# A change to a kernel

A Trainium2 kernel in raw Bass. Each change is traced through the code before it is run; then its result is given, and at the end why.

## The inputs

From the reference program:

~~~python
D_MODEL = 1024
BATCH = 1
SEQ = 512
DEPTH = 1
NSA_HEADS = 16
NSA_KV_GROUPS = 4
NSA_Q_PER_GROUP = NSA_HEADS // NSA_KV_GROUPS
NSA_HEAD_DIM = 64
CMP_BLOCK = 32
CMP_STRIDE = 16
CMP_HIDDEN = 4 * NSA_HEAD_DIM
SEL_BLOCK = 64
SEL_TOPK = 8
WINDOW = 512
Q_BLOCK = 64
SSM_D_INNER = 2 * D_MODEL
SSM_HEAD_DIM = 64
SSM_HEADS = SSM_D_INNER // SSM_HEAD_DIM
SSM_GROUPS = 4
SSM_STATE = 128
SSM_CONV = 4
SSM_CHUNK = 128
FFN_HIDDEN = 2816
FFN_CONV = 3
Q_W = NSA_HEADS * NSA_HEAD_DIM
KV_W = NSA_KV_GROUPS * NSA_HEAD_DIM
NSA_GATE_W = 3 * NSA_HEADS
SSM_BC_W = SSM_GROUPS * SSM_STATE
SSM_XBC_W = SSM_D_INNER + 2 * SSM_BC_W
IN_SIZES = (Q_W, KV_W, KV_W, KV_W, KV_W, KV_W, KV_W, NSA_GATE_W, SSM_D_INNER, SSM_XBC_W, SSM_HEADS, D_MODEL, D_MODEL)
IN_W = Q_W + 6 * KV_W + NSA_GATE_W + SSM_D_INNER + SSM_XBC_W + SSM_HEADS + 2 * D_MODEL
EPS = 1e-6
NEG_INF = -1e30
kernel_name = 'hybrid_nsa_ssd_convglu_block'
~~~

The reference program's inputs, by name, type and shape:

~~~text
x: float32 [1, 512, 1024]
norm1_w: float32 [1, 1024]
w_in: float32 [1, 1024, 9808]
nsa_q_gain: float32 [1, 64]
nsa_k_gain: float32 [1, 3, 64]
cmp_pe_k: float32 [1, 32, 64]
cmp_pe_v: float32 [1, 32, 64]
cmp_wk1: float32 [1, 2048, 256]
cmp_wk2: float32 [1, 256, 64]
cmp_wv1: float32 [1, 2048, 256]
cmp_wv2: float32 [1, 256, 64]
ssm_conv_w: float32 [1, 4, 3072]
ssm_conv_b: float32 [1, 3072]
ssm_dt_bias: float32 [1, 32]
ssm_a_log: float32 [1, 32]
ssm_d: float32 [1, 32]
ssm_norm_w: float32 [1, 2048]
w_proj_a: float32 [1, 1024, 1024]
w_proj_b: float32 [1, 2048, 1024]
w_out: float32 [1, 1024, 1024]
norm2_w: float32 [1, 1024]
ffn_w_up: float32 [1, 1024, 5632]
ffn_conv_w: float32 [1, 3, 5632]
ffn_conv_b: float32 [1, 5632]
ffn_w_down: float32 [1, 2816, 1024]
~~~

## The kernel

This version passes the check below. Parts that the changes do not touch are left out, as marked.

~~~python
from contextlib import ExitStack
import concourse.bass as bass
from concourse import mybir
F32 = mybir.dt.float32
F32R = mybir.dt.float32r
I32 = mybir.dt.int32
ALU = mybir.AluOpType
ACT = mybir.ActivationFunctionType
AX = mybir.AxisListType
ds = bass.ds
P = 128
T = 512
NT = T // P
D = 1024
KD = D // P
G = 4
R = 4
DH = 64
NH = G * R
NC = (T - 32) // 16 + 1
SH = 32
SE = SH // G
SD = 2048
F = 2816
FB = F // P
EPS = 1e-6
NEG = -1e30
C_Q, C_KC, C_VC, C_KS, C_VS, C_KW, C_VW = 0, 1024, 1280, 1536, 1792, 2048, 2304
C_GATE, C_Z, C_X = 2560, 2608, 4656
C_B, C_C = C_X + SD, C_X + SD + 512
C_DT, C_GA, C_GB = 7728, 7760, 8784
CW, CB_, QG, KG = 0, 96, 120, 121
FW01, PEK, PEV = 0, 88, 104
FW2, FBI, N1, N2, SN = 0, 44, 88, 96, 104
PRE_BLOCKS = 9
GROUP_BLOCKS = 14
GATE_BLOCKS = 2 * KD
U_GRP = B_GRP = PRE_BLOCKS
U_GAT = B_GAT = PRE_BLOCKS + G * GROUP_BLOCKS
U_MRG = B_MRG = U_GAT + GATE_BLOCKS - 4
U_OUT, B_OUT = U_MRG + 3 * KD, B_MRG + 2 * KD
U_UP, B_UP = U_OUT + KD, B_OUT + KD
U_DN, B_DN = U_UP + 2 * FB, B_UP + 2 * FB
UNITS = U_DN + 3 * KD
BX, BB, BC, BZ, BF = 0, 4, 5, 6, 10
DVE_GRP = 124
class Count:
    def __init__(self, eng, sem):
        self.eng, self.sem, self.base, self.k, self.i, self.per = eng, sem, 0, 0, None, 0
    def value(self):
        return self.base + self.k if self.i is None else self.i * self.per + (self.base + self.k)
    def done(self, ins):
        ins.then_inc(self.sem, 1)
        self.k += 1
    def fence(self):
        self.eng.wait_ge(self.sem, self.value())
    def loop(self, i, per):
        self.base, self.k, self.i, self.per = self.base + self.k, 0, i, per
    def end(self, trips):
        assert self.k == self.per, (self.k, self.per)
        self.base, self.k, self.i = self.base + trips * self.per, 0, None
def wait_alone(eng, sem, value, passed):
    eng.wait_ge(sem, value)
    eng.sem_inc(passed, 1)
def program(nc, io, out, spill):
    with ExitStack() as ctx:
        def sb(name, shape, dt=F32, c=ctx):
            return c.enter_context(nc.sbuf_tensor(name, shape, dt))
        def bank(name):
            return ctx.enter_context(nc.psum_tensor(name, [P, 512], F32))
        def sem(name):
            return ctx.enter_context(nc.semaphore(name))
# ... lines 73 to 84 left out
        ph1 = ExitStack()
# ... lines 86 to 100 left out
        kcs = sb("kcs", [P, 2, G, 32], F32R, ph1)
# ... lines 102 to 111 left out
        cw2 = [sb(f"cw2_{i}", [P, 2, DH], c=pre) for i in range(2)]
        hid = sb("hid", [P, 4, G * NC], c=pre)
        kv_c = sb("kv_c", [NC, 2, G, DH], c=pre)
        sq_c = sb("sq_c", [NC, G, DH], c=pre)
        kdup = sb("kdup", [NC, G, 2, DH], c=pre)
        pre.close()
        tok = sb("tok", [P, 4, NT, P], c=ph1)
        sq = sb("sq", [P, NT, P], c=ph1)
        ss = sb("ss", [P, 4, 8], c=ph1)
        qs = [sb(f"qs{i}", [P, T], F32R, ph1) for i in range(R)]
        khh = [sb(f"khh{i}", [P, T], F32R, ph1) for i in range(2)]
        kll = [sb(f"kll{i}", [P, T], F32R, ph1) for i in range(2)]
        vcg = sb("vcg", [P, R, DH], c=ph1)
        hbias = [sb(f"hbias{i}", [P, T], c=ph1) for i in range(2)]
        cbias = sb("cbias", [P, NT, R, NC], c=ph1)
        cs = sb("cs", [P, NT, R, 32], c=ph1)
        cstat = sb("cstat", [P, 3, NT * R], c=ph1)
        WID = 1280
        off = {3: 0, 2: 512, 1: 896, 0: 1152}
        negmx = [sb(f"negmx{i}", [P, NT], c=ph1) for i in range(2)]
        rsum = [sb(f"rsum{i}", [P, NT], c=ph1) for i in range(2)]
        pscale = [sb(f"pscale{i}", [P, NT], c=ph1) for i in range(2)]
        offT = [0, 512, 896, 1152]
        junk = sb("junk", [P, T], c=ph1)
        obuf = [sb(f"obuf{i}", [P, T], c=ph1) for i in range(2)]
# ... lines 137 to 141 left out
        piece_c = sb("piece_c", [P, R * T], c=ph1)
        piece_d = sb("piece_d", [P, 3 * T], c=ph1)
        piece_e = sb("piece_e", [P, 9 * T], c=ph1)
        def cols_e(k, n=1):
            return piece_e[:, T * k:T * (k + n)]
# ... lines 147 to 156 left out
        pcT = piece_c[:, 0:T]
# ... lines 158 to 187 left out
        tb = [bank("t0"), bank("t1")]
# ... lines 189 to 195 left out
        t_fill, t_rel = sem("t_fill"), sem("t_rel")
# ... lines 197 to 204 left out
        tokn_ready, gcopy_ready = sem("tokn_ready"), sem("gcopy_ready")
        s_fill, s_rel, c_sub, c_exp, pc_ready = (sem(n) for n in (
            "s_fill", "s_rel", "c_sub", "c_exp", "pc_ready"))
        p_exp, p_ready, pv_done = sem("p_exp"), sem("p_ready"), sem("pv_done")
# ... lines 209 to 217 left out
        yT_hi, yT_lo, xr_loaded = sem("yT_hi_done"), sem("yT_lo_done"), sem("xr_loaded")
        mrg_ready, m_hi, m_lo = sem("mrg_ready"), sem("m_hi"), sem("m_lo")
        x2n_ready = [sem("x2n_ready0"), sem("x2n_ready1")]
        x1_ready, x1_rstd, o_ready = sem("x1_ready"), sem("x1_rstd"), sem("o_ready")
        out_done = [sem("out_done0"), sem("out_done1")]
        silu_u, u_conv, a_ready, a_hi, a_lo = (sem(n) for n in (
            "silu_u", "u_conv", "a_ready", "a_hi", "a_lo"))
        TP, TG = 14, 64
        SG = 1 + 8 * 3 + 1
        T_OUT = TP + TG * G
        T_H2 = T_OUT + KD
        T_DN = T_H2 + KD
        K_TOK, K_BACK, K_CMP, K_XZ, K_BT, K_ST, K_YO, K_Y = 0, 4, 14, 44, 52, 54, 57, 60
        K_UNIT = [10, 16, 20, 24, 28, 32, 36, 40]
        HEADS = ((0, 0, QG), (2, 0, KG + 1), (3, 0, KG + 2), (0, 1, QG), (1, 0, QG), (1, 1, QG))
        block = ctx.enter_context(nc.Block())
        def w_in_cols(c, n=P):
            return io["w_in"][0, :, c:c + n] if isinstance(c, int) else io["w_in"][0, :, ds(c, n)]
        @block.sync
        def _(sp):
            def load(u, slot, parts):
                if not isinstance(u, int) or u >= 2:
                    if isinstance(u, int):
                        sp.wait_ge(w_lo, u - 1)
                    else:
                        wait_alone(sp, w_lo, u - 1, sp_passed)
                for dst, src in parts:
                    sp.dma_start(dst, src).then_inc(w_loaded[slot], 16)
            def halves(slot, w, kt=8):
                v = w.rearrange("(k p) n -> p k n", p=P)
                h = kt // 2
                return [(wraw[slot][:, 0:h, :], v[:, 0:h, :]), (wraw[slot][:, h:kt, :], v[:, h:kt, :])]
            def sides(slot, w, m, v, n):
                return [(wraw[slot][:, :, 0:m], w.rearrange("(k p) n -> p k n", p=P)),
                        (wraw[slot][:, :, m:m + n], v.rearrange("(k p) n -> p k n", p=P))]
# ... lines 253 to 285 left out
            def qkv(u, slot, g, b):
                if b < 2:
                    return load(u, slot, halves(slot, w_in_cols(g * 256 + (C_Q + P * b))))
                k, v = ((C_KS, C_VS), (C_KW, C_VW))[b - 2]
                load(u, slot, sides(slot, w_in_cols(g * DH + k, DH), DH, w_in_cols(g * DH + v, DH), DH))
            def group_loads(g):
                for b in range(BF):
                    u, slot = g * GROUP_BLOCKS + (U_GRP + b), (U_GRP + b) % 2
                    if b < BB:
                        col = g * 512 + (C_X + P * (b - BX))
                    elif b < BZ:
                        col = g * P + (C_B if b == BB else C_C)
                    else:
                        col = g * 512 + (C_Z + P * (b - BZ))
                    load(u, slot, halves(slot, w_in_cols(col)))
# ... lines 301 to 307 left out
            def gate_unit(s, par):
                slot = (U_GAT - 4 + par) % 2
                load(s + (U_GAT - 4), slot, halves(slot, w_in_cols(s * P + C_GA)))
# ... lines 311 to 316 left out
            def y_back(i):
                sp.dma_start(yT[1][:, 4 * i:4 * i + 4, :].bitcast(F32),
                             spill[4 * i:4 * i + 4].rearrange("k p t -> p k t")).then_inc(y_loaded[i], 16)
# ... lines 320 to 324 left out
            def merge_unit(m, j, q):
                w = (io["w_proj_a"], io["w_proj_b"], io["w_proj_b"])[q][0, D * (q // 2):D * (q // 2 + 1), :]
                w = w[:, m * P:(m + 1) * P] if isinstance(m, int) else w[:, ds(m * P, P)]
                slot = (U_MRG + 3 * j + q) % 2
                load(m * 3 + (U_MRG + q), slot, halves(slot, w))
# ... lines 330 to 333 left out
            def out_unit(m, j):
                w = io["w_out"][0, :, ds(m * P, P)] if not isinstance(m, int) else io["w_out"][0, :, m * P:(m + 1) * P]
                load(m + U_OUT, (U_OUT + j) % 2, halves((U_OUT + j) % 2, w))
# ... lines 337 to 383 left out
            def lo(u, slot):
                pool.wait_ge(w_hi, u + 1)
                nc.gpsimd.tensor_tensor(wlo[slot][:, :, :], wraw[slot][:, :, :], whi[slot][:, :, :].bitcast(F32),
                                        ALU.subtract).then_inc(w_lo, 1)
# ... lines 388 to 391 left out
        CONSTS = 9
        @block.tensor
        def _(pe):
            def fill(tau):
                if not isinstance(tau, int) or tau >= 2:
                    pe.wait_ge(t_rel, tau - 1)
            def transposes(tau, par, pieces):
                fill(tau)
                for dst, src in pieces:
                    n = src.shape[0]
                    last = nc.tensor.transpose(dst, src, ident[0:n, 0:n])
                last.then_inc(t_fill, 1)
            def ktile(par, slot, kk, movs, k, last):
                hi, lo = movs[0][:, k, :], movs[1][:, k, :]
                w, wl = whi[slot][:, kk, :], wlo[slot][:, kk, :]
                nc.tensor.matmul(gb[par][:, :], w, hi, start=k == 0, stop=False)
                nc.tensor.matmul(gb[par][:, :], w, lo, start=False, stop=False)
                return nc.tensor.matmul(gb[par][:, :], wl, hi, start=False, stop=last)
            def gemm(B, par, units, movs, between=None):
                pe.wait_ge(g_rel, B - 1) if (not isinstance(B, int) or B >= 2) else None
                total = sum(n for _, _, n in units)
                k = 0
                for u, slot, n in units:
                    pe.wait_ge(w_lo, u + 1)
                    for kk in range(n):
                        if between and k in between:
                            between[k]()
                        ins = ktile(par, slot, kk, movs, k, k == total - 1)
                        k += 1
                    ins.then_inc(mm_done, 1)
            def start_of(rnd, tau0, src, ready, u0, b0, movs):
                def columns(k):
                    if k in ready:
                        pe.wait_ge(*ready[k])
                    tau = tau0 + k
                    transposes(tau, tau % 2, [(tb[tau % 2][:, P * i:P * (i + 1)], src[:, i, P * k:P * (k + 1)])
                                              for i in range(NT)])
# ... lines 429 to 440 left out
            def pre_gemm(b):
                gemm(b, b % 2, [(b, b % 2, 8)], hT)
# ... lines 443 to 487 left out
            with pe.Fori(0, G) as g:
                def T_(k):
                    return g * TG + (TP + k), (TP + k) % 2
                def grp_gemm(b, between=None):
                    i = g * GROUP_BLOCKS + (U_GRP + b)
                    gemm(i, (B_GRP + b) % 2, [(i, (U_GRP + b) % 2, 8)], hT, between)
                for b in range(4):
                    tau, par = T_(K_TOK + b)
                    pe.wait_ge(g_rel, g * GROUP_BLOCKS + (B_GRP - 4 + b + 1))
                    transposes(tau, par, [(tb[par][:, P * i:P * (i + 1)], chan[:, b, P * i:P * (i + 1)])
                                          for i in range(NT)])
                def backs(es):
                    for e in es:
                        tau, par = T_(K_BACK + e)
                        pe.wait_ge(tokn_ready, g * 6 + (e + 1))
                        transposes(tau, par, [(tb[par][:, P * i:P * (i + 1)], tokn[:, e, i, :]) for i in range(NT)])
                def comp_scores():
                    pe.wait_ge(r_lo, g * 6 + 8)
                    pe.wait_ge(s_rel, g * SG + 1)
                    for i in range(NT):
                        for r in range(R):
                            o = (i * R + r) * 32
                            for a in range(2):
                                ins = nc.tensor.matmul(s0[:, o:o + 32], qs[r][:, P * i:P * (i + 1)],
                                                       kcs[:, a, ds(g, 1), :].rearrange("p a c -> p (a c)"),
                                                       start=a == 0, stop=a == 1)
                    ins.then_inc(s_fill, 1)
                grp_gemm(BX)
                grp_gemm(BX + 1, {4: lambda: backs((0, 1)), 5: lambda: backs((2,)), 7: lambda: backs((3,))})
                backs((4,))
                def scores(n):
                    r, br = n // 2, n % 2
                    for q, (bk, tiles) in enumerate(((s0, (3,)), (s1, (2,)), (s2, (1, 0)))):
                        if n == 1:
                            pe.wait_ge(s_rel, g * SG + 4)
                        elif n:
                            pe.wait_ge(s_rel, g * SG + (1 + 3 * (n - 1) + q + 1))
                        for i in tiles:
                            o = 256 if i == 0 else 0
                            w = P * (i + 1)
                            for k in (khh[br], kll[br]):
                                ins = nc.tensor.matmul(bk[:, o:o + w], qs[r][:, P * i:P * (i + 1)], k[:, 0:w],
                                                       start=k is khh[br], stop=k is kll[br])
                        ins.then_inc(s_fill, 1)
                pe.wait_ge(r_lo, g * 6 + 4)
                scores(0)
                for n in range(8):
                    r, br = n // 2, n % 2
                    if 0 < n < 7:
                        scores(n + 1)
                    def comp_transposes():
                        pe.wait_ge(pc_ready, g + 1)
                        for q in range(2):
                            tau, par = T_(K_CMP + q)
                            transposes(tau, par, [(tb[par][:, P * i:P * (i + 1)],
                                                   cs[:, 2 * q + i, :, :].rearrange("p r c -> p (r c)"))
                                                  for i in range(2)])
                    def p_transposes(js):
                        pe.wait_ge(p_ready, g * 8 + (n + 1))
                        for j in js:
                            tau, par = T_(K_UNIT[n] + j)
                            transposes(tau, par, [(tb[par][:, P * (i - j):P * (i - j + 1)],
                                                   prob[n % 2][:, off[i] + P * j:off[i] + P * (j + 1)])
                                                  for i in range(j, NT)])
                    between = {3: lambda: p_transposes((0, 1)), 6: lambda: p_transposes((2, 3))}
                    if n == 0:
                        between = {1: lambda: backs((5,)), 3: comp_scores, 5: lambda: scores(1),
                                   7: lambda: p_transposes((0, 1))}
                    if n == 1:
                        between[1] = comp_transposes
                    grp_gemm(BX + 2 + n, between)
                    if n == 0:
                        p_transposes((2, 3))
                    orow = ob[DH * (r % 2):DH * (r % 2) + DH, :]
                    if n == 4:
                        pe.wait_ge(y_ready, g * 6 + 1)
                    for j in range(NT):
                        pe.wait_ge(t_rel, g * TG + (TP + K_UNIT[n] + j + 1))
                        w = P * (NT - j)
                        ins = nc.tensor.matmul(orow[:, P * j:T], tok[:, 2 + br, j, DH:P], pT[:, offT[j]:offT[j] + w],
                                               start=br == 0 and j == 0, stop=False)
                    if n == 1:
                        pe.wait_ge(gcopy_ready, g + 1)
                    if br == 1:
                        ins = nc.tensor.matmul(orow, vcg[:, r, :], pcT[:, :], start=False, stop=True)
                    ins.then_inc(pv_done, 1)
                def xz_transposes(c):
                    pe.wait_ge(xc_ready, g + 1)
                    pe.wait_ge(g_rel, g * GROUP_BLOCKS + (B_GRP + BZ + 4))
                    for q, src in enumerate((xc, zchan)):
                        tau, par = T_(K_XZ + 2 * c + q)
                        transposes(tau, par, [(tb[par][:, P * b:P * (b + 1)], src[:, b, P * c:P * (c + 1)])
                                              for b in range(4)])
                grp_gemm(BF, {3: lambda: xz_transposes(0), 4: lambda: xz_transposes(1),
                              6: lambda: xz_transposes(2), 7: lambda: xz_transposes(3)})
                def seg(k):
                    pe.wait_ge(am_ready, g * 8 + (k + 1))
                    if k >= 2:
                        pe.wait_ge(seg_exp, g * 8 + (k - 1))
                    for h in range(4):
                        ins = nc.tensor.matmul((s1, s2)[k % 2][:, P * h:P * (h + 1)], amask[k % 2][:, h, :],
                                               tri_le[:, :], start=True, stop=True)
                    ins.then_inc(seg_fill, 1)
# ... lines 591 to 599 left out
                seg(1)
                pe.wait_ge(t_rel, g * TG + (TP + K_BT + 2))
                for c in range(3):
                    tau, par = T_(K_ST + c)
# ... lines 604 to 645 left out
                    def U(q):
                        return m2 * 6 + (U_MRG + 3 * j + q), (U_MRG + 3 * j + q) % 2, 8
# ... lines 648 to 650 left out
            def back(src, tau, par, need):
                pe.wait_ge(g_rel, need)
                transposes(tau, par, [(tb[par][:, P * i:P * (i + 1)], src[:, P * i:P * (i + 1)]) for i in range(NT)])
            def project(m, j, u0, b0, t0, ntiles, mov, between=None):
                n = len(ntiles)
                between = dict(between or {})
                if not isinstance(m, int) or m:
                    between[3] = lambda: back(ochan[1 - j], m + (t0 - 1), (t0 + j - 1) % 2, m + b0)
                gemm(m + b0, (b0 + j) % 2, [(m * n + (u0 + q), (u0 + n * j + q) % 2, ntiles[q]) for q in range(n)],
                     mov, between)
            def projections(u0, b0, t0, ntiles, mov, between):
                project(0, 0, u0, b0, t0, ntiles, mov, between)
                with pe.Fori(0, KD // 2 - 1) as m2:
                    project(m2 * 2 + 1, 1, u0, b0, t0, ntiles, mov)
                    project(m2 * 2 + 2, 0, u0, b0, t0, ntiles, mov)
                project(KD - 1, 1, u0, b0, t0, ntiles, mov)
                back(ochan[1], t0 + KD - 1, (t0 + KD - 1) % 2, b0 + KD)
            pe.wait_ge(m_lo, KD - 2)
            projections(U_OUT, B_OUT, T_OUT, (8,), mT, {6: lambda: pe.wait_ge(m_lo, KD - 1), 7: lambda: pe.wait_ge(m_lo, KD)})
            start_of(1, T_H2, xres, {0: (x2n_ready[0], NT), KD // 2: (x2n_ready[1], NT)}, U_UP, B_UP, h2T)
            with pe.Fori(1, FB) as j:
                for q in range(2):
                    gemm(j * 2 + (B_UP + q), (B_UP + q) % 2, [(j * 2 + (U_UP + q), (U_UP + q) % 2, 8)], h2T)
            pe.wait_ge(a_lo, FB - 2)
            projections(U_DN, B_DN, T_DN, (8, 8, FB - 16), aT, {FB - 2: lambda: pe.wait_ge(a_lo, FB)})
        @block.scalar
        def _(act):
            seq = Count(act, act_seq)
            def hi(u, slot):
                if not isinstance(u, int) or u >= 2:
                    act.wait_ge(mm_done, u - 1)
                act.wait_ge(w_loaded[slot], 16 * u + (32 if slot == 0 else 16))
                nc.scalar.activation(whi[slot][:, :, :], wraw[slot][:, :, :], ACT.Copy).then_inc(w_hi, 1)
            def t_wait(tau):
                act.wait_ge(t_fill, tau + 1)
            def split_h(rnd, src_tau, wcol, dst):
                for k in range(KD):
                    tau = src_tau + k
                    t_wait(tau)
                    if k >= 2 or rnd:
                        act.wait_ge(h_lo, rnd * KD + k - 1)
                    nc.scalar.activation(hstage[k % 2][:, :], tb[tau % 2][:, :], ACT.Copy,
                                         scale=pcol[:, 2, wcol + k:wcol + k + 1]).then_inc(t_rel, 1)
                    act.wait_ge(t_rel, tau + 1)
                    nc.scalar.activation(dst[0][:, k, :], hstage[k % 2][:, :], ACT.Copy).then_inc(h_hi, 1)
# ... lines 696 to 706 left out
            for i in (2, 3):
                nc.scalar.activation(xt[:, i, :], xt[:, i, :], ACT.Copy, scale=rstd[:, i:i + 1]).then_inc(xn_ready, 1)
            t_wait(0)
            nc.scalar.activation(pcol[:, :, :], tb[0][:, 0:384].rearrange("p (q n) -> p q n", q=3), ACT.Copy).then_inc(t_rel, 1)
            act.wait_ge(t_rel, 1)
# ... lines 712 to 717 left out
            def stack_tokens(b):
                act.wait_ge(mm_done, b + 1)
                q, blk = (b - 1) // 2, (b - 1) % 2
                src = gb[b % 2]
                for half in range(2):
                    rows_ = src[DH * half:DH * (half + 1), :]
                    gg = 2 * blk + half
                    nc.scalar.activation(cst[q][0:DH, gg, :], rows_[:, 0:T:2], ACT.Copy).then_inc(cst_ready, 1)
                    ins_ = nc.scalar.activation(cst[q][DH:P, gg, :], rows_[:, 1:T:2], ACT.Copy)
                    if half == 0:
                        ins_.then_inc(cst_ready, 1)
                ins_.then_inc(g_rel, 1)
            hi(3, 1)
            stack_tokens(1)
            t_wait(9)
            seq.done(nc.scalar.activation(gates[:, :, :], tb[1][:, :].rearrange("p (i n) -> p i n", i=NT)[:, :, 0:48],
                                          ACT.Sigmoid))
# ... lines 735 to 739 left out
            def first_chan(b):
                hi(5 + b + 2, (5 + b) % 2)
                nc.scalar.activation(chan[:, b, :], gb[(5 + b) % 2][:, :], ACT.Copy).then_inc(g_rel, 1)
# ... lines 743 to 746 left out
            first_chan(0)
            t_wait(10)
            for q in range(4):
                ins = nc.scalar.activation(hid[:, q, :], tb[0][:, q * G * NC:(q + 1) * G * NC], ACT.Silu)
# ... lines 751 to 753 left out
            first_chan(1)
            t_wait(11)
            nc.scalar.activation(kv_c[:, :, :, :].rearrange("p q g d -> p (q g d)"), tb[1][0:NC, :], ACT.Copy).then_inc(t_rel, 1)
            first_chan(2)
            t_wait(12)
            nc.scalar.activation(dec[:, :, :, :].rearrange("p q i h -> p (q i h)"), tb[0][:, 0:384], ACT.Exp).then_inc(t_rel, 1)
            first_chan(3)
            t_wait(13)
            nc.scalar.activation(kcT[:, :, 0:NC], tb[1][:, 0:P].rearrange("p (g c) -> p g c", g=G)[:, :, 0:NC], ACT.Copy,
                                 scale=pcol[:, 0, KG:KG + 1]).then_inc(t_rel, 1)
            act.wait_ge(t_rel, TP)
            nc.scalar.activation(kcs[:, 0, :, :], kcT[:, :, :], ACT.Copy).then_inc(kcs_hi, 1)
            act.drain().then_inc(bar[2], 1)
            act.wait_ge(bar[2], 3)
# ... lines 768 to 770 left out
            with act.Fori(0, G) as g:
                def T_(k):
                    return g * TG + (TP + k), (TP + k) % 2
                def took(b):
                    u = g * GROUP_BLOCKS + (U_GRP + b)
                    hi(u + 2, (U_GRP + b) % 2)
                    return gb[(B_GRP + b) % 2]
                def evac_tok(b):
                    tau, par = T_(K_TOK + b)
                    t_wait(tau)
                    nc.scalar.activation(tok[:, b, :, :].rearrange("p i n -> p (i n)"), tb[par][:, :], ACT.Copy).then_inc(t_rel, 1)
                def evac_chan(b):
                    src = took(BF + b)
                    nc.scalar.activation(chan[:, b, :], src[:, :], ACT.Copy).then_inc(g_rel, 1)
                def evac_x(b):
                    src = took(b)
                    q = b - BX
                    if q >= 2:
                        act.wait_ge(conv_done, g * 6 + (q - 1))
                    nc.scalar.activation(xraw[q % 2][:, :], src[:, :], ACT.Copy).then_inc(g_rel, 1)
                def evac_z(b):
                    src = took(b)
                    if b == BZ:
                        act.wait_ge(z_stored, g * 64 + 64)
                    nc.scalar.activation(zchan[:, b - BZ, :], src[:, :], ACT.Copy).then_inc(g_rel, 1)
# ... lines 796 to 798 left out
                for e, (_, _, gain) in enumerate(HEADS):
                    tau, par = T_(K_BACK + e)
                    t_wait(tau)
                    act.wait_ge(r_lo, g * 6 + (e + 1))
                    nc.scalar.activation(full[e % 2][:, :], tb[par][:, :], ACT.Copy, scale=pcol[:, 0, gain:gain + 1]).then_inc(t_rel, 1)
# ... lines 804 to 808 left out
                def spill_out(e, kt, dst, make, stored):
                    make(dst).then_inc(y_ready, 1)
                    act.wait_ge(y_ready, g * 6 + (e + 1))
                    if e >= 2:
                        act.sem_inc(t_rel, 1)
                    act.dma_start(spill[ds(kt, 1)].rearrange("a p t -> p (a t)"), dst).then_inc(stored, 16)
                def o_out(pair):
                    act.wait_ge(pv_done, g * 8 + (4 * pair + 4))
                    act.wait_ge(o_stored[pair], g * 16 + 16)
                    spill_out(pair, g * 2 + pair, obuf[pair][:, :],
                              lambda dst: nc.scalar.activation(dst, ob[:, :], ACT.Copy), o_stored[pair])
                def exps(n):
                    for i in (3, 2, 1, 0):
                        act.wait_ge(s_rel, g * SG + (min(n, 1) + 3 * n + {3: 0, 2: 1, 1: 2, 0: 2}[i] + 1))
                        o, w = off[i], P * (i + 1)
                        nc.scalar.activation(prob[n % 2][:, o:o + w], sneg[n % 2][:, o:o + w], ACT.Exp, scale=-1.0,
                                             bias=negmx[n % 2][:, i:i + 1],
                                             accum_out=rsum[n % 2][:, i:i + 1]).then_inc(p_exp, 1)
                exps(0)
                act.wait_ge(c_sub, g + 1)
                cs3 = cs[:, :, :, :].rearrange("p i r c -> p (i r) c")[:, :, 0:NC]
                nc.scalar.activation(cs3, cs3, ACT.Exp).then_inc(c_exp, 1)
                for n in range(8):
                    if n == 4:
                        o_out(0)
                    if n == 1:
                        for q in range(2):
                            tau, par = T_(K_CMP + q)
                            t_wait(tau)
                            nc.scalar.activation(pcT[:, 256 * q:256 * (q + 1)], tb[par][:, 0:256], ACT.Copy).then_inc(t_rel, 1)
                    for j in range(NT):
                        tau, par = T_(K_UNIT[n] + j)
                        w = P * (NT - j)
                        t_wait(tau)
                        if n > 0 and j == 0:
                            act.wait_ge(pv_done, g * 8 + n)
                        nc.scalar.activation(pT[:, offT[j]:offT[j] + w], tb[par][:, 0:w], ACT.Copy).then_inc(t_rel, 1)
                    if n < 7:
                        exps(n + 1)
                    b = BX + 2 + n
                    (evac_x if b < BZ else evac_z)(b)
                    if n == 6:
                        act.wait_ge(conv_done, g * 6 + 6)
                        nc.scalar.activation(xc[:, :, :], xc[:, :, :], ACT.Silu).then_inc(xc_ready, 1)
                o_out(1)
                for c in range(NT):
                    tau, par = T_(K_XZ + 2 * c)
                    t_wait(tau)
                    nc.scalar.activation(Xt[:, c, :], tb[par][:, :], ACT.Copy).then_inc(t_rel, 1)
                    t_wait(tau + 1)
                    nc.scalar.activation(zs[:, c, :], tb[1 - par][:, :], ACT.Silu).then_inc(t_rel, 1)
                evac_chan(0)
                for q in range(2):
                    tau, par = T_(K_BT + q)
                    t_wait(tau)
                    nc.scalar.activation(Bt[:, 2 * q:2 * q + 2, :].rearrange("p c n -> p (c n)"), tb[par][:, 0:256],
                                         ACT.Copy).then_inc(t_rel, 1)
                def seg_e(k):
                    act.wait_ge(seg_fill, g * 8 + (k + 1))
                    if k >= 2:
                        act.wait_ge(ymm, g * 8 + (k - 1))
                    nc.scalar.activation(Ldec[k % 2][:, :, :].rearrange("p h n -> p (h n)"), (s1, s2)[k % 2][:, :],
                                         ACT.Exp).then_inc(seg_exp, 1)
                seg_e(0)
                seg_e(1)
                for c in range(3):
                    tau, par = T_(K_ST + c)
                    t_wait(tau)
                    dst = state[:, 0, :] if c == 0 else stc[:, c - 1, :]
                    nc.scalar.activation(dst, tb[par][:, :], ACT.Copy).then_inc(t_rel, 1)
                evac_chan(1)
                for k in range(8):
                    if k < 6:
                        seg_e(k + 2)
                    if k % 2 == 1 and k < 7:
                        tau, par = T_(K_YO + k // 2)
                        t_wait(tau)
                        nc.scalar.activation(yoff[:, k // 2, :], tb[par][:, :], ACT.Copy).then_inc(t_rel, 1)
                    if k >= 3 and k % 2 == 1:
# ... lines 888 to 898 left out
                for b in range(4):
                    tau, par = T_(K_Y + b)
                    t_wait(tau)
                    spill_out(2 + b, g * 4 + (8 + b), zchan[:, b, :], lambda dst: nc.scalar.activation(
                        dst, tb[par][:, :], ACT.Copy, scale=pcol[:, 2, ds(g * 4 + (SN + b), 1)]), z_stored)
# ... lines 904 to 919 left out
                    def took(q):
                        hi(m2 * 6 + (U_MRG + 3 * j + q + 2), (U_MRG + 3 * j + q) % 2)
# ... lines 922 to 932 left out
            def o_tokens(m, j, t0, freed):
                t_wait(m + t0)
                act.wait_ge(freed, m + 1)
                nc.scalar.activation(otok[j][:, :, :].rearrange("p i n -> p (i n)"), tb[(t0 + j) % 2][:, :],
                                     ACT.Copy).then_inc(t_rel, 1)
            def o_chan(m, j, b0):
                nc.scalar.activation(ochan[j][:, :], gb[(b0 + j) % 2][:, :], ACT.Copy).then_inc(g_rel, 1)
            def out_block(m, j):
                if not isinstance(m, int) or m:
                    o_tokens(m - 1, 1 - j, T_OUT, x1_ready)
                act.wait_ge(mm_done, m + (U_OUT + 1))
                o_chan(m, j, B_OUT)
                hi(m + (U_OUT + 2), (U_OUT + j) % 2)
# ... lines 946 to 957 left out
            def silu_gate(j):
                act.wait_ge(u_conv, j * 2 + 4)
                nc.scalar.activation(u_c[0][:, :], u_c[0][:, :], ACT.Silu).then_inc(silu_u, 1)
            def a_round(j):
                act.wait_ge(a_ready, j + 1)
                dst = aT[0][:, j, :] if isinstance(j, int) else aT[0][:, ds(j, 1), :].rearrange("p a t -> p (a t)")
                nc.scalar.activation(dst, u_a[:, :], ACT.Copy).then_inc(a_hi, 1)
            def up(j, first):
                for q in range(2):
                    hi(j * 2 + (U_UP + q + 2), (U_UP + q) % 2)
                    if not first and q == 0:
                        silu_gate(j - 1)
                    act.wait_ge(u_conv, j * 2 + (q + 1))
                    nc.scalar.activation(u_raw[q][:, :], gb[(B_UP + q) % 2][:, :], ACT.Copy).then_inc(g_rel, 1)
                    if not first and q == 0:
                        a_round(j - 1)
# ... lines 974 to 978 left out
            def down(m, j, last):
                if not isinstance(m, int) or m:
                    store(m - 1, 1 - j)
                for q in range(3):
                    act.wait_ge(mm_done, m * 3 + (U_DN + q + 1))
                    if q == 2:
                        o_chan(m, j, B_DN)
                    if not last or q == 0:
                        hi(m * 3 + (U_DN + q + 2), (U_DN + 3 * j + q) % 2)
            def store(m, j):
                o_tokens(m, j, T_DN, o_ready)
                act.wait_ge(o_ready, m + 3)
                dst = out[0].rearrange("(i p) d -> p i d", p=P)
                dst = dst[:, :, m * P:(m + 1) * P] if isinstance(m, int) else dst[:, :, ds(m * P, P)]
                act.dma_start(dst, otile[j][:, :, :]).then_inc(out_done[j], 16)
# ... lines 994 to 1002 left out
        def _(dve):
            seq = Count(dve, dve_seq)
            V = nc.vector
# ... lines 1006 to 1027 left out
            def lo_h(rnd, dst):
                for k in range(KD):
                    dve.wait_ge(h_hi, rnd * KD + k + 1)
                    V.tensor_tensor(dst[1][:, k, :], hstage[k % 2][:, :], dst[0][:, k, :].bitcast(F32),
                                    ALU.subtract).then_inc(h_lo, 1)
            def normalise(src, dst):
                for i in range(NT):
                    seq.done(V.tensor_scalar(dst[:, i, :], src[:, i, :], rstd[:, i:i + 1], None, ALU.mult))
                seq.fence()
# ... lines 1037 to 1104 left out
            with dve.Fori(0, G) as g:
                seq.loop(g, DVE_GRP)
                def rel(k):
                    dve.wait_ge(t_rel, g * TG + (TP + k + 1))
                def head_bias(r):
                    seq.done(V.scalar_tensor_tensor(hbias[r % 2][:, :], negdist[:, :], slopes[:, ds(g * R + r, 1)],
                                                    cmask[:, :], ALU.mult, ALU.add))
                def conv(q):
                    col = g * 4 + q if q < 4 else g + (16 if q == 4 else 20)
                    w = [pcol[:, 0, ds(col + (24 * s + CW), 1)] for s in range(4)]
                    x_, y_ = xraw[q % 2], xc[:, q, :]
                    dve.wait_ge(g_rel, g * GROUP_BLOCKS + (B_GRP + BX + q + 1))
                    seq.done(V.tensor_scalar(y_, x_[:, :], w[3], pcol[:, 0, ds(col + CB_, 1)], ALU.mult, ALU.add))
                    for s in range(1, 4):
                        seq.fence()
                        ins_ = V.scalar_tensor_tensor(y_[:, s:T], x_[:, 0:T - s], w[3 - s], y_[:, s:T], ALU.mult, ALU.add)
                        if s < 3:
                            seq.done(ins_)
                    ins_.then_inc(conv_done, 1)
                gcols = gates[:, :, ds(g * 12, 12)].rearrange("p i (r b) -> p i r b", b=3)
                cs3 = cs[:, :, :, :].rearrange("p i r c -> p (i r) c")[:, :, 0:NC]
                for r in range(R):
                    ins = V.tensor_copy(vcg[32 * r:32 * r + NC, r, :], vc_all[:, ds(g, 1), :].rearrange("p a c -> p (a c)"))
                    if r < R - 1:
                        seq.done(ins)
                ins.then_inc(gcopy_ready, 1)
                for r in range(R):
                    seq.done(V.scalar_tensor_tensor(cbias[:, :, r, :], negdist_c[:, :, :], slopes[:, ds(g * R + r, 1)],
                                                    cmask_c[:, :, :], ALU.mult, ALU.add))
                head_bias(0)
                for b in range(4):
                    rel(K_TOK + b)
                    seq.done(V.tensor_tensor(sq[:, :, :], tok[:, b, :, :], tok[:, b, :, :], ALU.mult))
                    seq.fence()
# ... lines 1139 to 1146 left out
                                    src.unsqueeze(2).broadcast_to((P, NT, 2, DH)),
                                    rs.unsqueeze(2).broadcast_to((P, NT, 2, DH)), ALU.mult).then_inc(tokn_ready, 1)
                def head_lo(e):
                    dve.wait_ge(r_hi, g * 6 + (e + 1))
                    if e in (1, 2):
                        V.tensor_tensor(kll[e - 1][:, :], full[e % 2][:, :], khh[e - 1][:, :].bitcast(F32),
                                        ALU.subtract).then_inc(r_lo, 1)
                    else:
                        low = qs[max(e - 2, 0)][DH:P, :]
                        V.tensor_tensor(low, full[e % 2][DH:P, :], low.bitcast(F32), ALU.subtract).then_inc(r_lo, 1)
                for e in range(3):
                    head_lo(e)
                conv(0)
                head_lo(3)
                head_lo(4)
                def ttr(n):
                    r = n // 2
                    for q, (bk, tiles) in enumerate(((s0, (3,)), (s1, (2,)), (s2, (1, 0)))):
                        wait_alone(dve, s_fill, g * SG + (min(n, 1) + 3 * n + q + 1), dve_passed)
                        for i in tiles:
                            o, w = 256 if i == 0 else 0, P * (i + 1)
                            ins_ = V.tensor_tensor_reduce(sneg[n % 2][:, off[i]:off[i] + w], bk[:, o:o + w],
                                                          hbias[r % 2][:, P * (3 - i):T], -1.0, 3e38, ALU.add, ALU.min,
                                                          negmx[n % 2][:, i:i + 1])
                        ins_.then_inc(s_rel, 1)
# ... lines 1172 to 1181 left out
                def comp_probs():
                    dve.wait_ge(c_exp, g + 1)
                    seq.done(V.tensor_reduce(cstat[:, 0, :], cs3, AX.X, ALU.add))
                    seq.fence()
                    seq.done(V.reciprocal(cstat[:, 1, :], cstat[:, 0, :]))
                    seq.fence()
                    seq.done(V.tensor_tensor(cstat[:, 2, :].rearrange("p (i r) -> p i r", i=NT),
                                             cstat[:, 1, :].rearrange("p (i r) -> p i r", i=NT),
                                             anyvis[:, :].unsqueeze(2).broadcast_to((P, NT, R)), ALU.mult))
                    seq.fence()
                    seq.done(V.tensor_tensor(cstat[:, 0, :].rearrange("p (i r) -> p i r", i=NT),
                                             cstat[:, 2, :].rearrange("p (i r) -> p i r", i=NT), gcols[:, :, :, 0], ALU.mult))
                    seq.fence()
                    V.tensor_tensor(cs3, cs3, cstat[:, 0, :].unsqueeze(2).broadcast_to((P, NT * R, NC)),
                                    ALU.mult).then_inc(pc_ready, 1)
# ... lines 1197 to 1204 left out
                        pr = prob[n % 2][:, off[i]:off[i] + P * (i + 1)]
                        ins_ = V.tensor_scalar(pr, pr, pscale[n % 2][:, i:i + 1], None, ALU.mult)
                        if i < NT - 1:
                            seq.done(ins_)
                    ins_.then_inc(p_ready, 1)
                for n in range(8):
                    scale(n)
                    if n % 2 == 1 and n < 7:
                        head_bias(n // 2 + 1)
                        seq.fence()
                    if n < 7:
                        ttr(n + 1)
                    if n == 0:
                        comp_probs()
                    if n < 5:
                        conv(1 + n)
                def bc(ap, n=SE, w=DH):
                    return ap.unsqueeze(2).broadcast_to((P, n, w))
                def heads(ap):
                    return ap.rearrange("p (e d) -> p e d", e=SE)
                def am(k):
                    c, half = k // 2, k % 2
                    if k >= 2:
                        dve.wait_ge(seg_fill, g * 8 + (k - 1))
                    V.tensor_tensor(amask[k % 2][:, :, :], gt[:, :].unsqueeze(1).broadcast_to((P, 4, P)),
                                    bc(adt[:, c, ds(g * SE + 4 * half, 4)], 4, P), ALU.mult).then_inc(am_ready, 1)
                am(0)
                am(1)
                for c in range(NT):
                    rel(K_XZ + 2 * c)
                    ins = V.tensor_tensor(heads(xdt[:, c, :]), heads(Xt[:, c, :]), bc(dt_all[:, c, ds(g * SE, SE)]), ALU.mult)
                    if c < 3:
                        seq.done(ins)
                        seq.fence()
                        ins = V.tensor_tensor(heads(xdt2[:, c, :]), heads(xdt[:, c, :]),
                                              bc(dec[:, 1, c, ds(g * SE, SE)]), ALU.mult)
                    ins.then_inc(xdt_ready, 1)
                dve.wait_ge(s_fill, g * SG + SG)
# ... lines 1243 to 1302 left out
                    def one(t, k):
                        return t[:, ds(k, 1), :].rearrange("p a t -> p (a t)")
# ... lines 1305 to 1343 left out
                def tap(n):
                    q3, c0 = (1, FW01 + 44 * n) if n < 2 else (2, (FW2, FBI)[n - 2])
                    c0 += FB * q
                    return pcol[:, q3, j + c0:j + c0 + 1] if isinstance(j, int) else pcol[:, q3, ds(j + c0, 1)]
# ... lines 1348 to 1355 left out
            def u_product(j):
                dve.wait_ge(u_conv, j * 2 + 4)
                dve.wait_ge(silu_u, j + 1)
                V.tensor_tensor(u_a[:, :], u_c[0][:, :], u_c[1][:, :], ALU.mult).then_inc(a_ready, 1)
                dve.wait_ge(a_ready, j + 1)
            def a_rest(j):
                dve.wait_ge(a_hi, j + 1)
                sl = (lambda t: t[:, j, :]) if isinstance(j, int) else (
                    lambda t: t[:, ds(j, 1), :].rearrange("p a t -> p (a t)"))
                V.tensor_tensor(sl(aT[1]), u_a[:, :], sl(aT[0]).bitcast(F32), ALU.subtract).then_inc(a_lo, 1)
                dve.wait_ge(a_lo, j + 1)
# ... lines 1367 to 1385 left out
_INS = ['x', 'norm1_w', 'w_in', 'nsa_q_gain', 'nsa_k_gain', 'cmp_pe_k', 'cmp_pe_v', 'cmp_wk1', 'cmp_wk2', 'cmp_wv1',
        'cmp_wv2', 'ssm_conv_w', 'ssm_conv_b', 'ssm_dt_bias', 'ssm_a_log', 'ssm_d', 'ssm_norm_w', 'w_proj_a',
        'w_proj_b', 'w_out', 'norm2_w', 'ffn_w_up', 'ffn_conv_w', 'ffn_conv_b', 'ffn_w_down']
def kernel(**inputs):
# ... lines 1390 to 1394 left out
    for name in _INS:
        a = np.ascontiguousarray(inputs[name])
        arrays[f"in_{name}"] = a
        io[name] = nc.dram_tensor(f"in_{name}", a.shape, mybir.dt.from_np(a.dtype), kind="ExternalInput").ap()
    out = nc.dram_tensor("out", (1, T, D), F32, kind="ExternalOutput").ap()
    spill = nc.dram_tensor("spill", (24, P, T), F32, kind="Internal").ap()
# ... lines 1401 to 1404 left out
~~~

## The check

Each version is built for the chip and then run in the instruction-level simulator with its race detector on. The run must end, and the outputs must be finite and agree with the reference within bounds. A version can fail by a data race, a semaphore race, a deadlock, NaN or inf, wrong values, a read of memory that it has not written, or a refusal by the build. The simulator fills memory that was never written with NaN and refuses most reads of bytes that still belong to an earlier tile.

## Change 1, to the kernel above

~~~diff
--- before.py
+++ after.py
@@ -43,7 +43,7 @@
 U_DN, B_DN = U_UP + 2 * FB, B_UP + 2 * FB
 UNITS = U_DN + 3 * KD
 BX, BB, BC, BZ, BF = 0, 4, 5, 6, 10
-DVE_GRP = 124
+DVE_GRP = 125
 class Count:
     def __init__(self, eng, sem):
         self.eng, self.sem, self.base, self.k, self.i, self.per = eng, sem, 0, 0, None, 0
@@ -121,6 +121,7 @@
         qs = [sb(f"qs{i}", [P, T], F32R, ph1) for i in range(R)]
         khh = [sb(f"khh{i}", [P, T], F32R, ph1) for i in range(2)]
         kll = [sb(f"kll{i}", [P, T], F32R, ph1) for i in range(2)]
+        kcg = sb("kcg", [P, 2, 32], F32R, ph1)
         vcg = sb("vcg", [P, R, DH], c=ph1)
         hbias = [sb(f"hbias{i}", [P, T], c=ph1) for i in range(2)]
         cbias = sb("cbias", [P, NT, R, NC], c=ph1)
@@ -227,8 +228,8 @@
         T_OUT = TP + TG * G
         T_H2 = T_OUT + KD
         T_DN = T_H2 + KD
-        K_TOK, K_BACK, K_CMP, K_XZ, K_BT, K_ST, K_YO, K_Y = 0, 4, 14, 44, 52, 54, 57, 60
-        K_UNIT = [10, 16, 20, 24, 28, 32, 36, 40]
+        K_TOK, K_BACK, K_CMP, K_XZ, K_BT, K_ST, K_YO, K_Y = 0, 4, 18, 44, 52, 54, 57, 60
+        K_UNIT = [10, 14, 20, 24, 28, 32, 36, 40]
         HEADS = ((0, 0, QG), (2, 0, KG + 1), (3, 0, KG + 2), (0, 1, QG), (1, 0, QG), (1, 1, QG))
         block = ctx.enter_context(nc.Block())
         def w_in_cols(c, n=P):
@@ -502,6 +503,7 @@
                         pe.wait_ge(tokn_ready, g * 6 + (e + 1))
                         transposes(tau, par, [(tb[par][:, P * i:P * (i + 1)], tokn[:, e, i, :]) for i in range(NT)])
                 def comp_scores():
+                    pe.wait_ge(gcopy_ready, g + 1)
                     pe.wait_ge(r_lo, g * 6 + 8)
                     pe.wait_ge(s_rel, g * SG + 1)
                     for i in range(NT):
@@ -509,8 +511,7 @@
                             o = (i * R + r) * 32
                             for a in range(2):
                                 ins = nc.tensor.matmul(s0[:, o:o + 32], qs[r][:, P * i:P * (i + 1)],
-                                                       kcs[:, a, ds(g, 1), :].rearrange("p a c -> p (a c)"),
-                                                       start=a == 0, stop=a == 1)
+                                                       kcg[:, a, :], start=a == 0, stop=a == 1)
                     ins.then_inc(s_fill, 1)
                 grp_gemm(BX)
                 grp_gemm(BX + 1, {4: lambda: backs((0, 1)), 5: lambda: backs((2,)), 7: lambda: backs((3,))})
@@ -551,13 +552,12 @@
                                                   for i in range(j, NT)])
                     between = {3: lambda: p_transposes((0, 1)), 6: lambda: p_transposes((2, 3))}
                     if n == 0:
-                        between = {1: lambda: backs((5,)), 3: comp_scores, 5: lambda: scores(1),
-                                   7: lambda: p_transposes((0, 1))}
+                        between = {1: lambda: backs((5,)), 4: comp_scores, 6: lambda: scores(1)}
                     if n == 1:
-                        between[1] = comp_transposes
+                        between[7] = comp_transposes
                     grp_gemm(BX + 2 + n, between)
                     if n == 0:
-                        p_transposes((2, 3))
+                        p_transposes((0, 1, 2, 3))
                     orow = ob[DH * (r % 2):DH * (r % 2) + DH, :]
                     if n == 4:
                         pe.wait_ge(y_ready, g * 6 + 1)
@@ -567,7 +567,7 @@
                         ins = nc.tensor.matmul(orow[:, P * j:T], tok[:, 2 + br, j, DH:P], pT[:, offT[j]:offT[j] + w],
                                                start=br == 0 and j == 0, stop=False)
                     if n == 1:
-                        pe.wait_ge(gcopy_ready, g + 1)
+                        pe.wait_ge(t_rel, g * TG + (TP + K_CMP + 2))
                     if br == 1:
                         ins = nc.tensor.matmul(orow, vcg[:, r, :], pcT[:, :], start=False, stop=True)
                     ins.then_inc(pv_done, 1)
@@ -831,11 +831,6 @@
                 for n in range(8):
                     if n == 4:
                         o_out(0)
-                    if n == 1:
-                        for q in range(2):
-                            tau, par = T_(K_CMP + q)
-                            t_wait(tau)
-                            nc.scalar.activation(pcT[:, 256 * q:256 * (q + 1)], tb[par][:, 0:256], ACT.Copy).then_inc(t_rel, 1)
                     for j in range(NT):
                         tau, par = T_(K_UNIT[n] + j)
                         w = P * (NT - j)
@@ -843,6 +838,11 @@
                         if n > 0 and j == 0:
                             act.wait_ge(pv_done, g * 8 + n)
                         nc.scalar.activation(pT[:, offT[j]:offT[j] + w], tb[par][:, 0:w], ACT.Copy).then_inc(t_rel, 1)
+                    if n == 1:
+                        for q in range(2):
+                            tau, par = T_(K_CMP + q)
+                            t_wait(tau)
+                            nc.scalar.activation(pcT[:, 256 * q:256 * (q + 1)], tb[par][:, 0:256], ACT.Copy).then_inc(t_rel, 1)
                     if n < 7:
                         exps(n + 1)
                     b = BX + 2 + n
@@ -1123,6 +1123,7 @@
                     ins_.then_inc(conv_done, 1)
                 gcols = gates[:, :, ds(g * 12, 12)].rearrange("p i (r b) -> p i r b", b=3)
                 cs3 = cs[:, :, :, :].rearrange("p i r c -> p (i r) c")[:, :, 0:NC]
+                seq.done(V.tensor_copy(kcg[:, :, :], kcs[:, :, ds(g, 1), :].rearrange("p h a c -> p h (a c)")))
                 for r in range(R):
                     ins = V.tensor_copy(vcg[32 * r:32 * r + NC, r, :], vc_all[:, ds(g, 1), :].rearrange("p a c -> p (a c)"))
                     if r < R - 1:
@@ -1156,7 +1157,6 @@
                         V.tensor_tensor(low, full[e % 2][DH:P, :], low.bitcast(F32), ALU.subtract).then_inc(r_lo, 1)
                 for e in range(3):
                     head_lo(e)
-                conv(0)
                 head_lo(3)
                 head_lo(4)
                 def ttr(n):
@@ -1214,10 +1214,10 @@
                         seq.fence()
                     if n < 7:
                         ttr(n + 1)
+                    if n < 6:
+                        conv(n)
                     if n == 0:
                         comp_probs()
-                    if n < 5:
-                        conv(1 + n)
                 def bc(ap, n=SE, w=DH):
                     return ap.unsqueeze(2).broadcast_to((P, n, w))
                 def heads(ap):
~~~

### Trace

1. The hunks, in order.
- `DVE_GRP` 124 to 125: the per-group count of `seq` on the vector queue.
- `kcg`: new SBUF tensor [128, 2, 32] F32R, 256 bytes per partition, ahead of `vcg`.
- `K_CMP` 14 to 18 and `K_UNIT[1]` 16 to 14: indices tau, banks `tb[tau % 2]`, `t_fill`, `t_rel`.
- `comp_scores`: added wait on `gcopy_ready`; moving operand becomes `kcg[:, a, :]`.
- PE `between` tables for n = 0 and n = 1; all four `p_transposes` of n = 0 now follow the gemm.
- PE at n = 1: the `gcopy_ready` wait becomes `t_rel >= g*TG + TP + K_CMP + 2`.
- ACT: the two `pcT` copies move behind the four `pT` copies of n = 1.
- DVE: a copy `kcs` to `kcg` under `seq.done`.
- DVE: `conv(0)` leaves the head part; `conv(n)` for n < 6 runs after `ttr(n + 1)` and before `comp_probs`.

2. Does the count close? The new copy is one `seq.done`. `conv` has three (one `tensor_scalar`, then s = 1, 2); it ran for q = 0..5 and still does, six times. `comp_probs` only moves. So 124 + 1 = 125, and `assert self.k == self.per` holds. Fences use `value()`, which follows program order, so moved blocks get consistent values.

3. The tau order. PE, group 0, relative to TP: n = 0 issues `backs((5,))` at 9, then after the gemm 10, 11, 12, 13. n = 1 issues at k = 3 units 14, 15; at k = 6 units 16, 17; at k = 7 comp 18, 19. n = 2 begins at 20. ACT takes 10..13 at n = 0, then 14..17, then 18, 19, then 20. Both sides are monotonic with no gap or repeat, and the total stays 64. `fill(tau)` waits `t_rel >= tau - 1`, that is, tile tau-2 has left the same bank; for 20 that is `pcT` tile 18. Parity `(TP + k) % 2` follows the constants on both engines.

4. Is `pcT` complete before PE reads it? Previously its tiles preceded unit 1, so the pv wait covered them. Now the pv wait of n = 1 reaches only TP+18, while the copies are numbers TP+19 and TP+20. The new wait asks for `TP + 18 + 2` = TP+20, exactly the second copy's increment. Both copies and the `pT` copies are on ACT, a strict FIFO queue per the Trainium skill's PSUM page. No later tile can supply that increment: tile 20 is transposed only after this wait.

5. Does removing the n = 1 `gcopy_ready` wait leave `vcg` unordered? PE now waits `gcopy_ready >= g + 1` in `comp_scores` at n = 0, earlier in the same queue than the first `vcg` read (n = 1, br = 1). Covered.

6. `kcg` against its readers. The copy is issued before the four `vcg` copies, the last of which carries `gcopy_ready`; the copies for r = 0..2 rest on that same increment. VectorE is a strict FIFO, and its DRAIN holds the next operation's start, so the last copy's completion follows the first's. Overwriting in group g+1: DVE in group g runs `ttr(1)`, waiting `s_fill >= g*SG + 5`, and the fourth increment is `comp_scores`, on the in-order PE queue. The next copy follows in program order.

7. Are the bytes of `kcs` ready for DVE? ACT writes the high half, `then_inc(kcs_hi, 1)`, then drains into `bar[2]` and waits for 3. The writer of the low half and the other sides of the barrier are left out. `kcT` is read to form the low half and PE used both halves from group 0 under `r_lo`. The printed lines show no missing order, but do not fully prove this one.

8. Legality of the copy. Source `kcs[:, :, ds(g, 1), :]` is [128, 2, 1, 32], rearranged to [128, 2, 32], equal to the destination. Dim 0 carries all 128 partitions. DVE already writes F32R (`kll`), though its printed F32R reads use `bitcast(F32)`, mostly inside two-input subtractions; a same-dtype copy preserves already rounded values. The matmul moving shape stays [128, 32] F32R. No printed rule refuses it. The total of SBUF cannot be formed; growth is 256 bytes. `kcg` takes the first bytes that `vcg` held, which DVE also wrote at group start.

9. Could the moved `conv` block ACT? `evac_x(2 + n)` waits `conv_done >= g*6 + (n + 1)`, i.e. `conv(n)`. At n = 0 ACT does tiles 10..13, `exps(1)`, then waits for `conv(0)`. DVE reaches it after `scale(0)` and `ttr(1)`; the latter needs `scores(1)`, issued by PE at k = 6 of the BX+2 gemm. That gemm needs block BX out, done by `evac_x(0)`, which has no `conv_done` wait. At n = 3, `evac_x(5)` needs `conv(3)`, behind `ttr(4)`, whose `scores(4)` PE issues at the start of n = 3, before gemm BX+5. At n = 6, Silu needs six: `conv(5)` is at DVE n = 5 behind `ttr(6)`, from `scores(6)` at PE n = 5. Each dependence points backward.

10. `xraw` reuse: `evac_x(q)` overwrites slot q % 2 only after `conv(q - 2)`; `conv(q)` waits for its `g_rel` number. The next group's first two writes come after ACT waited for `conv_done >= g*6 + 6`. `xc` is written later than before, still ahead of Silu. Aliases of these buffers lie in left-out lines.

11. PE at n = 0. `backs((5,))` at k = 1 needs `tokn_ready` 6. `comp_scores` at k = 4 needs `r_lo` g*6+8; that value matches an initial 2 plus six heads, since ACT's head e reuses `full` under g*6+e+1. `scores(1)` at k = 6 needs `s_rel` 4, from `ttr(0)` and the compressed part, which precede the DVE loop. None waits for `conv(0)`. Then `p_transposes` needs `p_ready` 1 from `scale(0)`, and tile 12 needs tile 10 taken by ACT, which is past `c_sub`.

12. PE at n = 1. k = 3 needs `scale(1)`, behind `conv(0)` and `comp_probs`; `comp_probs` needs `c_exp`, issued by ACT before its loop. k = 6 needs ACT at tile 14: past `evac_x(2)`, whose `conv(0)` is done, and past `pv_done` 1, issued by PE at n = 0. k = 7 needs `pc_ready`, from DVE n = 0. ACT then takes 18 and 19 before `exps(2)`. No cycle forms.

13. Overwriting of `pcT` and `cs`. ACT writes `pcT` in the next group only after `o_out(1)` waited for `pv_done` g*8+8. `cs` is read later than before at tiles 18 and 19; the next group's DVE writes come after its `rel` waits on later tiles. Both close.

14. Weighing. No fault follows from the printed lines. The riskiest new access is the DVE read of `kcs` into `kcg`: its consumers are closed by `pe.wait_ge(gcopy_ready, g + 1)`, while its producer order rests on the barrier partly left out. A lost `pcT` order is closed by the wait on `K_CMP + 2`. The forecast is that the version passes; the remainder of doubt is the F32R copy and the hidden producer of the low half.

Verdict before the run: it passes the check (chance of passing: 82 in 100).

### Result

The version passed the check.

## Why change 1 passed

A near version failed with a data race:

~~~text
RaceCondition: Single-core race (core 0)
WRITE(piece_c) without proper synchronization with prior op READ(piece_c) which is PE instruction #567, but this WRITE is only synchronized with PE instructions through #557.
Prior Instruction I-1496 :  PE Matmult out=[dt.float32@ob_set:[[512, 64], [1, 512]]] in=[dt.float32@piece_c_set:[[2048, 128], [1, 512]], dt.float32@vcg_set:[[256, 128], [1, 64]]] start_tensor_calc=False stop_tensor_calc=True tile_size=(128, 64) tile_position=(0, 0)  update:S[pv_done]++1
[cut]
~~~

From that version to this one:

~~~diff
--- before.py
+++ after.py
@@ -567,4 +567,6 @@
                         ins = nc.tensor.matmul(orow[:, P * j:T], tok[:, 2 + br, j, DH:P], pT[:, offT[j]:offT[j] + w],
                                                start=br == 0 and j == 0, stop=False)
+                    if n == 1:
+                        pe.wait_ge(t_rel, g * TG + (TP + K_CMP + 2))
                     if br == 1:
                         ins = nc.tensor.matmul(orow, vcg[:, r, :], pcT[:, :], start=False, stop=True)
~~~

The riskiest place is `pcT` at n = 1. The two copies into it now follow the four `pT` copies on ACT, as tiles `K_CMP + q` = 18 and 19 against `K_UNIT[1]` = 14. The loop before the product waits, at j = 3, for `t_rel >= g*TG + TP + 18`, which the four `pT` copies of tiles 14 to 17 satisfy. The `pcT` copies make increments TP + 19 and TP + 20, so only `pe.wait_ge(t_rel, g * TG + (TP + K_CMP + 2))` puts both ahead of the matmul that reads `pcT[:, :]`.

The near version lacks exactly that wait, and its message shows the result: a write of `piece_c`, which holds `pcT`, is not ordered with the read by the PE matmul #567 over `vcg`, the one that updates `pv_done`. The write is synchronized with PE only through #557. The printed part of the message names the reader, not the writer; the writer is likely an ACT copy into `pcT`, which waits for its `t_fill` alone. That the order decides is a rule of the code and the message.

Earlier, tiles 14 and 15 preceded unit 1's tiles 16 to 19, so the pv wait covered the copies. The simulator pass settles nothing about the chip, where neither version was run.

The trace in hindsight. The forecast was right. Step 4 decided it: pv wait TP + 18, copies TP + 19 and TP + 20, new wait TP + 20; the near version's race confirms it.

Step 6 rests on false words: "its DRAIN holds the next operation's start". The Trainium skill's VectorE page says a next operation that is not held starts earlier, and that DRAIN is no visibility fence. The conclusion stands otherwise: the `vcg[32 * r:...]` outputs for r = 1 to 3 start in a new quadrant each, so by that page's model they are held until all earlier Vector instructions finish.

Step 7 rested on left-out lines for the low half of `kcs`, and step 11 on those that signal `c_sub`. The pass settles both, and the F32R copy of step 8, for build and simulator.

To carry over. When copies move behind others on a counted semaphore, recompute the count that each reader already waits for: a wait that covered the copies by their old place in the order may stop short of their new increments.
